# A change to a kernel

A Trainium2 kernel in Tile. Each change is traced through the code before it is run; then its result is given, and at the end why.

## The inputs

From the reference program:

~~~python
D_MODEL = 1024
BATCH = 1
SEQ = 256
DEPTH = 2
N_META = 16
BLOCK_Q = 128
ROPE_THETA = 10000.0
RMS_EPS = 1e-6
DA_HEADS = 8
DA_HEAD_DIM = 64
DSA_HEADS = 16
DSA_HEAD_DIM = 64
IDX_HEADS = 8
IDX_DIM = 64
TOPK_MAX = 256
DSA_QKV = DSA_HEADS * DSA_HEAD_DIM
DSA_SPLITS = [DSA_QKV, 2 * DSA_QKV, 3 * DSA_QKV,
              3 * DSA_QKV + IDX_HEADS * IDX_DIM,
              3 * DSA_QKV + IDX_HEADS * IDX_DIM + IDX_DIM]
DSA_IN_WIDTH = DSA_SPLITS[-1] + IDX_HEADS
ROPE_DIM = 64
BIG_SCORE = 1e30
FFN_HIDDEN = 2816
CONV_WIDTH = 3
N_EVEN = (DEPTH + 1) // 2
N_ODD = DEPTH // 2
D_PLE = 256
D_FF = 2816
EPS = 1e-6
N_NORMS = 5
NEG_BIG = -1e30
F_MIN = 1e-6
LB_MAX = 0.999
A_HEADS = 8
A_HEAD_DIM = 64
A_WIDTH = A_HEADS * A_HEAD_DIM
A_CHUNK = 128
B_HEADS = 4
B_KEY_DIM = 128
B_VAL_DIM = 128
B_KW = B_HEADS * B_KEY_DIM
B_VW = B_HEADS * B_VAL_DIM
B_CHUNK = 64
EVEN_IN = 2 * A_WIDTH + 2 * B_KW + 2 * B_VW
EVEN_OUT = A_WIDTH + B_VW
C_HEADS = 8
C_NOPE = 128
C_ROPE = 64
C_V = 128
def setup_inputs(seed=0):
    out = dict(first_inputs(seed))
    for name, value in second_inputs(seed + 1).items():
        if name != "x":
            out[name + "_2"] = value
    return out
def setup_inputs(seed=0):
    import zlib
    import numpy as np
    out = dict(_drawn_inputs(seed))
    spreads = {}
    factors = {'dsa_norm': 3.073,
     'dsa_idx_k_norm': 4.524,
     'final_norm': 2.771,
     'gmlp_v_norm_2': 8.0,
     'gmlp_b_s_2': 8.0,
     'hgrn_out_norm_2': 8.0,
     'mla_q_a_norm_2': 8.0,
     'mla_kv_a_norm_2': 8.0,
     'mla_q_norm_2': 8.0,
     'mla_k_norm_2': 8.0}
    for name, (base, spread) in spreads.items():
        noise = np.random.default_rng([zlib.crc32(name.encode()), seed]).standard_normal(out[name].shape)
        drawn = base * np.exp(spread * noise) if base else spread * noise
        out[name] = __import__('jax').numpy.asarray(drawn.astype(out[name].dtype))
    for name, factor in factors.items():
        out[name] = (out[name] * factor).astype(out[name].dtype)
    return out
~~~

## The kernel

This version passes the check below. Parts that the changes do not touch are left out, as marked.

~~~python
from contextlib import ExitStack, nullcontext
from functools import wraps
from itertools import chain
import numpy as np
import concourse.bass as bass
from concourse import mybir
F32 = mybir.dt.float32
F32R = mybir.dt.float32r
BF16 = mybir.dt.bfloat16
I32 = mybir.dt.int32
U8 = mybir.dt.uint8
AF = mybir.ActivationFunctionType
OP = mybir.AluOpType
AX = mybir.AxisListType
PSUM = bass.MemoryType.PSUM
NM = 16
TA = 272
TB = 256
NQ = NM - 2
TQ = TA - NQ
KD = 8
# ... lines 22 to 27 left out
def _tiles(w, cols=None, block=1, lead=1):
# ... lines 29 to 31 left out
    if m % 128:
        w = np.concatenate([w, np.zeros((k, 128 - m % 128), w.dtype)], axis=1)
        m = w.shape[1]
    t = w.reshape(k // 128, 128, m // (128 * block), block, 128).transpose(2, 0, 3, 1, 4)
    if lead > 1:
        first = t[:lead].transpose(1, 0, 2, 3, 4).reshape(-1, 128, 128)
        return np.concatenate([first, t[lead:].reshape(-1, 128, 128)], axis=0)
# ... lines 39 to 53 left out
def _group_cols(groups, q, k, v):
    cols = []
    for what, g in map(_step, groups):
        if what == "Q":
            cols += _halves(q + 256 * g, 4) + _halves(k + 256 * g, 4)
        elif what == "V":
            cols += list(range(v + 256 * g, v + 256 * g + 256))
    return cols
def _mla_tiles(d, what, i):
    if what in "KV":
        c = 128 * (what == "V")
        return _tiles(d["mla_w_kv_b_2"][0], [256 * h + c + e for h in range(4 * i, 4 * i + 4) for e in range(128)], 4)
    w = d["mla_w_q_b_2"][0]
    if what == "R":
        return _tiles(w, [192 * h + 128 + e for h in range(8) for e in range(64)], 4)
    return _tiles(w, [192 * i + e for e in range(128)])
def _pairs(a, b):
    k, m = a.shape
    both = np.stack([a.reshape(k, m // 128, 128), b.reshape(k, m // 128, 128)], axis=2)
    return both.reshape(k, 2 * m)
def _pad(w, n):
    return np.concatenate([w, np.zeros((w.shape[0], n - w.shape[1]), w.dtype)], axis=1)
def _plan():
# ... lines 77 to 96 left out
    plan += [
        ("dsa_x", 40, lambda d: _tiles(np.concatenate([
            _pad(d["dsa_w_in"][0][:, 3584:3656], 128),
            d["dsa_w_in"][0][:, _halves(3072, 4) + _halves(3328, 4)]], axis=1), None, 1, 3)),
# ... lines 101 to 105 left out
    plan += [
        ("ev_fq", 64, lambda d: _tiles(np.concatenate([ev(d, 1536, 2048), ev(d, 1024, 1536)], axis=1), None, 1, 3)),
        ("ev_n", 128, lambda d: _tiles(np.concatenate(
            [ev(d, 2048, 2560), ev(d, 512, 1024), ev(d, 2560, 3072), ev(d, 0, 512)], axis=1), None, 4)),
        ("ev_o", 64, lambda d: _tiles(np.roll(d["even_w_out_2"][0], 512, axis=0), None, 1, 3)),
    ]
    plan += glu(0, 1) + pp(0) + ple(0) + pp(1) + glu(1, 0)
    plan += [
        ("ml_in", 48, lambda d: _tiles(np.concatenate([
            d["mla_w_in_2"][0][:, 384:640], _pad(d["mla_w_in_2"][0][:, 640:704], 128),
            d["mla_w_in_2"][0][:, :384]], axis=1), None, 1, 3)),
# ... lines 117 to 124 left out
for _name, _w in (
    ("da_norm", 8), ("dsa_norm", 8), ("ffn_norm", 16), ("final_norm", 8), ("gains", 80), ("conv_w", 264),
    ("conv_b", 88), ("subln", 1), ("idxk", 1), ("lb", 4), ("onorm", 1), ("qa", 3), ("kva", 2), ("lam", 4), ("bs", 8), ("gqk", 2),
):
    COLS[_name] = (_n, _w)
    _n += _w
NCOL = _n
CI, CM, CC, CS, CG, CR, CF, NCST = 0, 128, 256, 528, 800, 1072, 1328, 1360
LINE = 256
TAGS = {"ru": "t0", "s": "t0", "rv": "t1", "z": "t1", "d": "t1", "ra": "t2", "rb_": "t2", "vt": "t3", "sq": "t4",
        "ro0": "t0", "ro1": "t1", "ro2": "t2", "ro3": "t3"}
BUFS = {"t2": 4, "dg": 1}
# ... lines 137 to 143 stand in the diff
    "mla": {"O": -8, "rkv": -30, "T": -15, "rbc": -15, "squares": 80, "rcol": -15, "kr": 50, "rq": -8, "A": -8, "bcast": -50, "K": 30},
    "glu11": {"rbc": -50, "bcast": -30},
    "ple1": {"rcol": -15, "weight": -15},
}
def part(f):
    @wraps(f)
    def moved(self, *a, **k):
        with self.earlier(f.__name__):
            return f(self, *a, **k)
    return moved
def lines(n):
    return -(-n * 4 // LINE) * LINE // 4
class Net:
    def __init__(self, tc, ctx, t, upto=99):
# ... lines 158 to 162 left out
        self.tmp = pool("tmp", 2)
        self.st = pool("st", 6)
# ... lines 165 to 170 left out
        self.pc, self.ps, self.po = [], None, None
# ... lines 172 to 176 left out
        self.held = False
        self.nt = 0
    def earlier(self, what):
        n = EARLIER.get(self.stage, {}).get(what, 0)
        return self.tc.high_priority(n) if n else nullcontext()
    def section(self, what=None):
        self.sec.close()
        if what:
            self.sec.enter_context(self.earlier(what))
    def tt(self, out, a, b, op, eng=None):
        (eng or self.nc.vector).tensor_tensor(out=out, in0=a, in1=b, op=op)
    def t_(self, shape, dt=F32, tag="t", pool=None, line=None):
        self.nt += 1
        pool = pool or self.tmp
        name = f"{tag}_{self.nt}"
        if pool is self.tmp:
            tag = TAGS.get(tag, tag)
        bufs = {"bufs": BUFS[tag]} if pool is self.tmp and tag in BUFS else {}
        if line:
            bufs["align_bytes"] = line
        return pool.tile(shape, dt, name=name, tag=tag, **bufs)
# ... lines 198 to 203 left out
    def sps(self, shape, tag="t"):
        return self.t_(shape, F32, tag, {"t": self.pt, "s": self.ps, "o": self.po}[tag])
    def psum(self, scope, attention, outputs=True):
# ... lines 207 to 209 left out
        self.ps = self.po = None
        self.held = False
        if attention:
            self.ps = pool(f"ps{self.nt}", 2)
        if attention and outputs:
            self.po = pool(f"po{self.nt}", 1)
# ... lines 216 to 218 left out
    def col(self, name, i=0, n=1, p=128, p0=0):
        c = COLS[name][0] + i
        return self.cols[p0:p0 + p, c:c + n]
# ... lines 222 to 230 left out
        self.raw = self.t_([128, G * 128], F32, "raw", self.rawp)
        self.piece(0, min(G, self.left))
    def load_ahead(self):
        now, self.raw = self.raw, self.t_([128, G * 128], F32, "raw", self.rawp)
        self.piece(0, G)
        self.ahead.append(self.raw)
        self.raw = now
# ... lines 238 to 241 left out
    def halves(self):
        q = LINE // 16
        return [self.t_([128, q + GS * 128], F32R, "w" + c, self.spl, LINE // 2)[:, q:] for c in "hl"]
    def ahead_of(self, key):
        self.begin(key)
        for i in (0, GS, 0, GS):
# ... lines 248 to 254 left out
            self.pre.append((h, l))
# ... lines 256 to 282 left out
    def proj(self, x, kt, T):
        p = self.acc()
        for k in range(kt):
            self.mm3(p[:, :T], self.weight(), (x[0][k], x[1][k]), k == 0, k == kt - 1)
        return p[:, :T]
    def projs(self, x, kt, T, n, lead=1, off=None, ready=None):
        off = off or [0] * n
        done = 0
        if lead > 1:
            free = "" if self.held or not self.ps else "sso" if self.po else "ss"
            ps = [self.sps([128, 512], free[i]) if i < len(free) else self.acc() for i in range(lead)]
            for k in range(kt):
                if ready:
                    ready(k)
                for p, f in zip(ps, off):
                    self.mm3(p[:, :T - f], self.weight(), (x[0][k][:, f:], x[1][k][:, f:]), k == 0, k == kt - 1)
            for p, f in zip(ps, off):
                yield p[:, :T - f]
# ... lines 301 to 313 stand in the diff
        if not together:
            for k in range(kt):
                mm(1, k, ws[k])
        return ps
    @part
    def split(self, h, l, src, scale=None):
        nc = self.nc
        if scale is None:
            nc.scalar.copy(out=h, in_=src)
            self.tt(l, src, h.bitcast(F32), OP.subtract)
        else:
            nc.scalar.mul(out=h, in_=src, mul=scale)
# ... lines 326 to 335 stand in the diff
        else:
            v_.tensor_scalar(out=v, in0=ssq, scalar1=plus, scalar2=1.0 / n, op0=OP.add, op1=OP.mult)
        v_.tensor_scalar(out=y.bitcast(I32), in0=v.bitcast(I32), scalar1=-0.5, scalar2=float(0x5F3759DF),
                         op0=OP.mult, op1=OP.add)
        if pooled:
            p = nc.gpsimd
            ts = lambda o, x, s, t: p.tensor_scalar(out=o, in0=x, scalar1=s, scalar2=t, op0=OP.mult, op1=OP.add)
            b = self.t_([128, c], F32, "rsb", self.st)[:k]
            self.tt(a, y, y, OP.mult, p)
            self.tt(a, a, v, OP.mult, p)
            ts(a, a, -0.5 * 0.375, 1.5 * 0.375)
            self.tt(y, a, y, OP.mult, p)
            self.tt(a, y, y, OP.mult, p)
            self.tt(a, a, v, OP.mult, p)
            ts(b, a, 1 / 0.375 ** 2, -10 / 3)
            self.tt(b, b, a, OP.mult, p)
            ts(b, b, 1 / 0.375 ** 2, 5.0)
            self.tt(out, b, y, OP.mult, p)
            return
        self.tt(a, y, y, OP.mult)
        stt(a, a, -0.5 * 0.375, v, OP.mult, OP.mult)
        stt(y, a, 1.5 * 0.375, y, OP.add, OP.mult)
        self.tt(a, y, y, OP.mult)
        stt(a, a, 1 / 0.375 ** 2, v, OP.mult, OP.mult)
        stt(a, a, -10 / 3, a, OP.add, OP.mult)
        stt(out, a, 5.0, y, OP.add, OP.mult)
    @part
    def squares(self, tiles, T, tag="sacc", scale=None, eng=None):
        nc = self.nc
        a = self.t_([128, TA], F32, tag, self.res)[:, :T]
        for k, x in enumerate(tiles):
            q = a if k == 0 else self.t_([128, TA], F32, "sq")[:, :T]
            nc.scalar.activation(out=q, in_=x, func=AF.Square, scale=1.0 if scale is None else scale[k])
# ... lines 369 to 372 left out
    def sums_t(self, a, T):
        n = {TA: 68, TQ: 86, TB: 128}[T]
        p = self.sps([128, T // n])
        a = a if isinstance(a, list) else [a]
        for j in range(T // n):
            for i, b in enumerate(a):
                self.nc.tensor.matmul(p[:n, j:j + 1], b[:, n * j:n * j + n], self.ones[:b.shape[0], :1],
                                      start=i == 0, stop=i == len(a) - 1)
        return p[:n]
    @part
    def rcol(self, a, T, n, tag, pooled=False):
        p = self.sums_t(a, T)
        r = self.t_([128, p.shape[1]], F32, tag, self.res)[:p.shape[0]]
        self.rsqrt(r, p, n, pooled)
        return r
    def diagonal(self, r, T):
        n, c = r.shape[0], r.shape[1]
        d = self.t_([128, T], F32, "dg")[:n].rearrange("p (c t) -> p c t", c=c)
        self.tt(d, self.ident[:n, :n].unsqueeze(1).to_broadcast([n, c, n]),
                r.unsqueeze(2).to_broadcast([n, c, n]), OP.mult)
        return d.rearrange("p c t -> p (c t)")
    def spread(self, d):
        p = self.sps([128, 512])[:, :d.shape[1]]
        self.nc.tensor.matmul(p, self.ones[:d.shape[0]], d, start=True, stop=True)
        return p
    @part
    def bcast(self, r, T):
        return self.spread(self.diagonal(r, T))
    @part
    def rbc(self, a, T, n, tag, pooled=False):
        c = self.rcol(a, T, n, tag + "c", pooled)
        r = self.t_([128, TA], F32, tag, self.res)[:, :T]
        self.nc.vector.tensor_copy(out=r, in_=self.bcast(c, T))
        return r, c
    def operand(self, kt, T, tag="x", pool=None):
        ts = [self.t_([128, kt, lines(T)], F32R, tag + c, pool or self.res, LINE) for c in "hl"]
        return [[t[:, k, :T] for k in range(kt)] for t in ts]
# ... lines 410 to 419 left out
    def setup(self, scope):
        nc, t = self.nc, self.t
        tile = lambda shape, name, dt=F32: self.res.tile(shape, dt, name=name)
        self.ones = tile([128, 128], "ones")
        nc.vector.memset(self.ones, 1.0)
        nc.scalar.activation(out=tile([128, 1], "one"), in_=self.ones[:, :1], func=AF.Exp)
        p = self.sps([128, 512])
        for i in range(12):
            nc.tensor.matmul(p[:, :128], self.ones, self.ones, start=True, stop=True)
# ... lines 429 to 435 left out
        self.raw = self.t_([128, G * 128], F32, "raw", self.rawp)
        self.ahead = [self.raw]
        at = 0
# ... lines 439 to 462 left out
    def rope(self, pool, ps, cr, sr, dst, off=0):
        nc = self.nc
        a, b = ps
        T = TA - off
        cr, sr = cr[:, off:], sr[:, off:]
        out = []
        for x, y, op, nm in ((a, b, OP.subtract, "ra"), (b, a, OP.add, "rb_")):
            u = self.t_([128, TA], F32, "ru")[:, :T]
            v = self.t_([128, TA], F32, "rv")[:, :T]
# ... lines 472 to 475 left out
            out.append(w)
# ... lines 477 to 480 left out
    def v_tile(self, p, r, vn, m):
        vt = self.t_([128, TA], F32, "vt")
        self.tt(vt, p, r, OP.mult)
        q = self.sps([128, 3, 128])
# ... lines 485 to 501 left out
    def weights_t(self, e, wk):
        pa = self.sps([128, 3, 128])
        pb = self.sps([128, 2, 128])
        aT = self.t_([128, 3, 128], F32, "aT", wk)
        bT = self.t_([16, 2, 128], F32, "bT", wk)
# ... lines 507 to 513 left out
    def mix(self, out, w, i, vn, c):
# ... lines 515 to 521 left out
    def out_proj(self, key, o, T, kt=KD, off=0):
        self.begin(key)
        self.held = True
        for m, p in enumerate(self.projs(o, kt, T, KD, 3 if kt == KD else 1)):
            with self.earlier("add"):
                self.tt(self.x[m][:, off:off + T], self.x[m][:, off:off + T], p, OP.add)
    def diff_attention(self, scope):
        nc = self.nc
        pool = scope.enter_context(self.tc.tile_pool(name="da", bufs=1))
        wk = scope.enter_context(self.tc.tile_pool(name="dw", bufs=2))
# ... lines 532 to 536 left out
        first = [next(ps)]
        r, _ = self.rbc([self.squares(self.x[0::2], TA), self.squares(self.x[1::2], TA, "sacc2", None, nc.vector)],
# ... lines 539 to 545 left out
        lp = self.t_([128, 2], F32, "lp", self.st)
        lc = self.col("lam", 0, 4, 64)
        self.tt(lp[:64, 0:1], lc[:, 0:1], lc[:, 1:2], OP.mult)
        self.tt(lp[:64, 1:2], lc[:, 2:3], lc[:, 3:4], OP.mult)
        q = self.sps([128, 2])
        nc.tensor.matmul(q, self.ones[:64, :], lp[:64], start=True, stop=True)
        le = self.t_([128, 2], F32, "le", self.st)
# ... lines 553 to 557 left out
        nc.vector.tensor_scalar(out=g8, in0=self.col("subln"), scalar1=0.8, scalar2=None, op0=OP.mult)
# ... lines 559 to 561 left out
        o = [pool.tile([128, KD, lines(TA)], F32R, name=n, align_bytes=LINE)[:, :, :TA] for n in ("oh", "ol")]
        def norms(po, n, c):
            ss = self.t_([128, c], F32, "oss", self.st)[:n]
            ro = self.t_([128, c], F32, "oro", self.st)[:n]
            sq = self.t_([128, 128], F32, "osq")
# ... lines 567 to 600 left out
        def outputs(g, ws):
            po = self.sps([128, 4, 128], "o")
# ... lines 603 to 642 left out
        def meta_out(h0, p):
# ... lines 644 to 648 left out
            po = self.sps([128, 4, 128], "s")
# ... lines 650 to 661 left out
        p, w, om, on = {}, {}, {}, {}
        for what, i in map(_step, DA):
# ... lines 664 to 697 left out
    def conv_ffn(self, layer, scope):
        nc = self.nc
        pool = scope.enter_context(self.tc.tile_pool(name=f"cf{layer}", bufs=1))
        wk = scope.enter_context(self.tc.tile_pool(name=f"cw{layer}", bufs=2))
        self.psum(scope, False)
        off, TO, pad = (0, TA, 2) if layer == 0 else (NQ, TB, 0)
        T = TA - off
# ... lines 705 to 713 left out
        gs, ready, ps, ys, ss = self.groups(f"up{layer}"), [], {}, {}, {}
        hi = lambda: next(gs, None)
        lo = lambda: ready.extend(next(gs, []))
# ... lines 717 to 725 left out
        def tile(n):
            ps[n] = self.acc()[:, :T]
            for k in range(KD):
                self.mm3(ps[n], ready.pop(0), (x[0][k], x[1][k]), k == 0, k == KD - 1)
# ... lines 730 to 775 left out
    def dsa(self, scope):
        nc = self.nc
        pool = scope.enter_context(self.tc.tile_pool(name="ds", bufs=1))
        wk = scope.enter_context(self.tc.tile_pool(name="sw", bufs=2))
# ... lines 780 to 803 left out
        sq = self.t_([128, TA], F32, "sq")
# ... lines 805 to 856 left out
        sc, es, zs, aTs, bTs, po = {}, {}, {}, {}, {}, {}
# ... lines 858 to 917 left out
        def pairs():
            for g in range(KD + 2):
# ... lines 920 to 930 left out
                if g > 1:
                    self.tt(o[1][:, g - 2, 2:], po.pop(g - 2), o[0][:, g - 2, 2:].bitcast(F32), OP.subtract)
                if 0 < g <= KD:
                    pair_weights(g - 1, *pt)
        def meta(h0):
            s = [self.sps([128, 4, 16], "s")[:2] for _ in range(2)]
# ... lines 937 to 941 left out
            m = self.t_([128, 8], F32, "m0", self.st)[:2]
            z = self.t_([128, 8], F32, "z0", self.st)[:2]
            e = self.t_([128, 8, 16], F32, "e0")[:2]
            bc = lambda v: v.unsqueeze(2).to_broadcast([2, 8, 16])
            for c in range(2):
                mc = m.rearrange("p (h c) -> p h c", c=2)[:, :, c]
                nc.vector.reduce_max(out=mc, in_=s[c], axis=AX.X)
                self.tt(e.rearrange("p (h c) k -> p h c k", c=2)[:, :, c], s[c],
                        mc.unsqueeze(2).to_broadcast([2, 4, 16]), OP.subtract)
            nc.scalar.activation(out=e, in_=e, func=AF.Exp, scale=0.125)
            nc.vector.reduce_sum(out=z, in_=e, axis=AX.X)
# ... lines 953 to 955 left out
        def meta_out(h0, e):
            pt = self.sps([128, 8, 2], "s")[:16]
# ... lines 958 to 961 left out
            po = self.sps([128, 4, 2], "s")
            for i in range(8):
                c = slice(64 * (h0 + i), 64 * (h0 + i) + 64)
                nc.tensor.matmul(po[64 * (i % 2):64 * (i % 2) + 64, i // 2], vn[:16, 0, c], aT[:, i], start=True, stop=True)
            g = slice(h0 // 2, h0 // 2 + 4)
            self.split(o[0][:, g, :2], o[1][:, g, :2], po)
        self.begin("dsa_in")
        ps = self.projs(x, KD, TA, 24, 1, [
            f for what, g in map(_step, DSA) if what in "QV" for f in ([NQ, NQ, 0, 0] if what == "Q" else [0, 0])])
        om = {}
        for what, i in map(_step, DSA):
            if what == "Q":
                for dst, f in ((qT, NQ), (kT, 0)):
                    self.rope(pool, [next(ps), next(ps)], cr, sr, dst[2 * i:2 * i + 2], f)
            elif what == "V":
                for j in range(2):
                    self.v_tile(next(ps), r, vn, 2 * i + j)
            self.section(what)
            if what == "I":
                index(i)
            elif what == "M":
                om[i] = meta(8 * i)
            elif what == "P":
# ... lines 985 to 989 left out
    def gated_rows(self, key, x, h, norm, rest):
        nc, N, LEAD = self.nc, 2 * FT, 2
        gs, ready, ps, ss, done, r = self.groups(key), [], {}, {}, 0, None
        hi = lambda: next(gs, None)
        lo = lambda: ready.extend(next(gs, []))
        def tile(n):
            ps[n] = self.acc()[:, :TB]
            for k in range(KD):
                self.mm3(ps[n], ready.pop(0), (x[0][k], x[1][k]), k == 0, k == KD - 1)
        def steps(n):
            m = n // 2
            if n % 2:
                self.tt(ss[m], ss[m], ps.pop(n), OP.mult)
                return
            if m:
                nc.scalar.copy(out=h[0][m - 1], in_=ss[m - 1])
            if n < N:
                ss[m] = self.t_([128, TA], F32, "s")[:, :TB]
                self.tt(ss[m], ps.pop(n), r, OP.mult)
                nc.scalar.activation(out=ss[m], in_=ss[m], func=AF.Silu)
            if m:
                self.tt(h[1][m - 1], ss[m - 1], h[0][m - 1].bitcast(F32), OP.subtract)
        with self.tc.manual_schedule(engines=self.compute):
            for _ in range(2):
                hi()
                lo()
            for i in range(LEAD):
                ps[i] = self.acc()[:, :TB]
            for k in range(KD):
                for i in range(LEAD):
                    self.mm3(ps[i], ready.pop(0), (x[0][k], x[1][k]), k == 0, k == KD - 1)
                if k % 4 == 3:
                    hi()
                    lo()
            for i, part in enumerate(norm, LEAD):
                r = part()
                hi()
                tile(i)
                lo()
            start = LEAD + len(norm)
            for i in range(start, N):
                hi()
# ... lines 1032 to 1035 left out
                lo()
# ... lines 1037 to 1041 left out
    def glu(self, key, x, r, scope, rest=None):
# ... lines 1043 to 1048 left out
        else:
# ... lines 1050 to 1052 left out
            for m in range(FT):
                pg, pu = next(ps), next(ps)
                self.section("unit")
# ... lines 1056 to 1068 left out
    def first_norm(self):
# ... lines 1070 to 1072 left out
        self.tt(gg, self.col("final_norm", 0, 8), self.col("gains", 0, 8), OP.mult)
# ... lines 1074 to 1077 left out
        for k in range(KD):
            for a, scale in zip(sums, (1.0, self.col("final_norm", k))):
                q = a if k == 0 else self.t_([128, TA], F32, "sq")[:, :TB]
                nc.scalar.activation(out=q, in_=h[k], func=AF.Square, scale=scale)
# ... lines 1082 to 1084 left out
        c2 = self.t_([128, 2], F32, "fc", self.st)
        c = []
        def columns():
            c.append(self.rcol(sums[0], TB, 1024, "rc"))
            v = self.t_([128, 2], F32, "fv", self.st)
            self.tt(v, c[0], self.sums_t(sums[1], TB), OP.mult)
            self.tt(v, v, c[0], OP.mult)
            self.rsqrt(c2, v, 1024)
            self.tt(c2, c2, c[0], OP.mult)
            c.append(self.diagonal(c2, TB))
        def rows():
            nc.vector.tensor_copy(out=r2, in_=self.spread(c[1]))
            return r2
        def residual(k):
            if k == 0:
                nc.vector.tensor_copy(out=r, in_=self.bcast(c[0], TB))
            nc.vector.scalar_tensor_tensor(out=h[k], in0=h[k], scalar=self.col("final_norm", k), in1=r,
# ... lines 1102 to 1104 left out
    def gain(self, layer, j):
        return lambda k: self.col("gains", 40 * layer + 8 * j + k)
    def swiglu(self, layer, j, scope):
        if layer == 0 and j == 0:
            x, r, rest = self.first_norm()
        else:
            rest = None
            x, a = self.next if layer and j == 0 else self.prep(self.gain(layer, 2 * j), TB)
            r, _ = self.rbc(a, TB, 1024, "r")
# ... lines 1114 to 1131 left out
    def last_ple_in(self):
# ... lines 1133 to 1136 left out
        nc.sync.dma_start(out=self.g4.rearrange("p b e -> p (b e)"),
                          in_=self.t["rows"][0:1, 640:1664].to_broadcast([128, 1024]))
    def first_ple(self, scope):
# ... lines 1140 to 1153 left out
        ss, sq, ps, ready = {}, {}, {}, []
        total = self.t_([128, TA], F32, "sacc", self.res)[:, :TB]
        gs = chain(self.groups("pg0"), self.groups("pp1", 4), self.ahead_of("gu10"))
        hi = lambda: next(gs)
        lo = lambda: ready.extend(next(gs))
        LEAD = 4
        def tile(n):
            ps[n] = self.acc()[:, :TB]
# ... lines 1162 to 1175 stand in the diff
            for k in range(2):
                w = ready.pop(0)
                for j in range(2):
# ... lines 1179 to 1184 stand in the diff
            for _ in range(2):
                hi()
                lo()
            for i in range(LEAD):
                ps[i] = self.acc()[:, :TB]
            for k in range(KD):
                for i in range(LEAD):
                    self.mm3(ps[i], ready.pop(0), (x[0][k], x[1][k]), k == 0, k == KD - 1)
# ... lines 1193 to 1237 stand in the diff
            self.rsqrt(c, p, 1024)
            d = self.diagonal(c, TB)
            lo()
            for f in copies:
                f()
            p = self.spread(d)
            hi()
            def add(m):
# ... lines 1246 to 1254 left out
            lo()
# ... lines 1256 to 1259 left out
        self.next = o, self.squares(self.x, TB)
# ... lines 1261 to 1263 left out
    def last_ple(self, scope):
# ... lines 1265 to 1268 left out
        r = self.rcol(a, TB, 1024, "rc")
# ... lines 1270 to 1272 left out
        ss = pool.tile([128, 2, 2], F32, name="ss")
        rr = pool.tile([128, 2, 1], F32, name="rr")
        self.begin("pg1")
        for b in range(2):
            ps = self.proj_n(x, KD, b == 0)
            self.section("unit")
            for j in range(2):
# ... lines 1280 to 1283 left out
                nc.scalar.activation(out=q, in_=mm[:, j, b], func=AF.Square, accum_out=ss[:, j, b:b + 1])
                if b == 0:
                    nc.gpsimd.tensor_scalar(out=ss[:, j, :1], in0=ss[:, j, :1], scalar1=1024e-6, scalar2=None, op0=OP.add)
                self.tt(mg[:, j, b], mm[:, j, b], g[:, b], OP.mult)
            self.section()
        for j in range(2):
            self.rsqrt(rr[:, j], ss[:, j, 1:2], 1024, plus=ss[:, j, 0:1])
            for b in range(2):
                p = self.acc() if j else self.sps([128, 512])
# ... lines 1293 to 1302 left out
    def even(self, scope):
        nc = self.nc
        pool = scope.enter_context(self.tc.tile_pool(name="ev", bufs=1))
        wk = scope.enter_context(self.tc.tile_pool(name="ew", bufs=2))
        self.psum(scope, True, False)
        W = 4 * TB
        big = lambda n, dt=F32: pool.tile([128, W], dt, name=n, align_bytes=LINE)
# ... lines 1310 to 1317 left out
        ws = pool.tile([128, 8, 128], F32, name="ws")
        nc.sync.dma_start(out=ws, in_=self.t["wsT"])
        nc.gpsimd.affine_select(out=ws, in_=ws, pattern=[[0, 8], [1, 128]], base=0, channel_multiplier=-1,
                                compare_op=OP.is_ge, fill=0.0)
        vnb = pool.tile([128, 512], F32, name="vnb")
        nc.sync.dma_start(out=vnb, in_=self.t["rows"][0:1, 0:512].to_broadcast([128, 512]))
        self.section()
        x, a = self.prep(self.gain(0, 1), TB)
        r, rc = self.rbc(a, TB, 1024, "r")
        self.section("lb")
        raw = self.col("lb", 0, 4)
        lb = pool.tile([128, 4], F32, name="lbt")
        ls = self.t_([128, 4], F32, "ls", self.st)
        lz = self.t_([128, 4], F32, "lz", self.st)
# ... lines 1332 to 1343 left out
        for h in range(4):
            p = next(ps)
# ... lines 1346 to 1361 left out
        for h in range(4):
            p = next(ps)
# ... lines 1364 to 1368 left out
        ps = self.proj_n(x, KD)
        for j in range(2):
            with self.earlier("vi"):
                nc.scalar.mul(out=vi[:, j], in_=ps[j], mul=rc[:, j:j + 1])
        sc = pool.tile([128, 8, 128], F32, name="sc")
        nc.gpsimd.memset(sc, 0.0)
        qes = [pool.tile([128, W], F32, name=f"qe{i}") for i in range(2)]
        def level(l):
            ke, qe = self.t_([128, W], F32, "lv", wk), qes[l % 2]
            if l < 3:
                n = 32 >> l
                half = lambda t, i: t.rearrange("p (b s i) -> p b s i", s=2, i=n)[:, :, i]
                ref = half(b, 0)[:, :, n - 1:n].to_broadcast([128, W // (2 * n), n])
                self.tt(half(ke, 1), half(b, 1), ref, OP.subtract)
                self.tt(half(ke, 0), ref, half(b, 0), OP.subtract)
                nc.scalar.activation(out=ke, in_=ke, func=AF.Exp)
                if l < 2:
                    self.tt(qe, q, ke, OP.mult)
                else:
                    self.tt(half(qe, 1), half(q, 1), half(ke, 1), OP.mult)
                self.tt(half(ke, 0), half(k, 0), half(ke, 0), OP.mult)
            else:
                v = b.rearrange("p (b i) -> p b i", i=8)
                self.tt(ke.rearrange("p (b i) -> p b i", i=8), v, v[:, :, 3:4].to_broadcast([128, W // 8, 8]), OP.subtract)
                nc.scalar.activation(out=qe, in_=ke, func=AF.Exp)
                nc.scalar.activation(out=ke, in_=ke, func=AF.Exp, scale=-1.0)
                self.tt(qe, q, qe, OP.mult)
                self.tt(ke, k, ke, OP.mult)
            for a in range(2):
                p = self.sps([128, 4, 128], "s")
                for i in range(4):
                    c = slice(128 * (4 * a + i), 128 * (4 * a + i) + 128)
                    nc.tensor.matmul(p[:, i], ke[:, c], qe[:, c], start=True, stop=True)
                nc.vector.copy_predicated(out=sc[:, 4 * a:4 * a + 4],
                                          mask=mk[:, l:l + 1].to_broadcast([128, 4, 128]), data=p)
        mix = pool.tile([128, 2, 1024], F32, name="mix")
        order = ExitStack()
# ... lines 1406 to 1414 stand in the diff
        nc.scalar.activation(out=d, in_=d, func=AF.Exp)
        self.tt(kd, k, d, OP.mult)
        qx = self.t_([128, W], F32, "qx", pool)
        nc.scalar.activation(out=qx, in_=b, func=AF.Exp)
        self.tt(qx, q, qx, OP.mult)
        ebl = pool.tile([128, 4, 4], F32, name="ebl")
        nc.scalar.activation(out=ebl, in_=b.rearrange("p (h c i) -> p h c i", h=4, i=64)[:, :, :, 63], func=AF.Exp)
        self.section("kn")
        kn = pool.tile([128, 2, 4, 128], F32, name="kn")
        for j in range(2):
            p = self.sps([128, 4, 128])
            for h in range(4):
# ... lines 1427 to 1432 stand in the diff
            p = self.sps([128, 4, 128])
            ro = slice(64 * (c % 2), 64 * (c % 2) + 64)
            for h in range(4):
                nc.tensor.matmul(p[:, h], kn[ro, c // 2, h], vi[ro, c // 2, 128 * h:128 * h + 128], start=True, stop=True)
            if c == 0:
                nc.vector.tensor_copy(out=S[1], in_=p)
            else:
                self.tt(S[c + 1], S[c], ebl[:, :, c:c + 1].to_broadcast([128, 4, 128]), OP.mult)
                self.tt(S[c + 1], S[c + 1], p, OP.add)
        self.section()
        ps_g = self.proj_n(x, KD)
        level(2)
# ... lines 1445 to 1467 stand in the diff
                for c in (2 * j, 2 * j + 1):
                    ro = slice(64 * (c % 2), 64 * (c % 2) + 64)
                    nc.tensor.matmul(p[ro, h], sc[:, 2 * h + j, ro], vi[:, j, 128 * h:128 * h + 128],
                                     start=True, stop=(c == 0))
# ... lines 1472 to 1495 stand in the diff
                t = pool.tile([128, 4, TB], F32R, name=f"mo{tag}", tag=tag, align_bytes=LINE)
                part += [t[:, i] for i in range(4)]
        def out_tiles(k0, k1):
            for k in range(k0, k1):
                p = self.sps([128, TB])
                c = (128 * k + 512) % 1024
# ... lines 1502 to 1508 stand in the diff
            nc.scalar.activation(out=u, in_=ps_u[j], func=AF.Gelu_apprx_tanh, scale=rc[:, j:j + 1])
            self.tt(mix[:, j, :512], mix[:, j, :512], u, OP.mult)
        self.section()
        self.begin("ev_o")
        self.held = True
        for m, p in enumerate(self.projs(mo, KD, TB, KD, 3, None, lambda k: k == 4 and out_tiles(4, 8))):
            with self.earlier("add"):
                self.tt(self.x[m], self.x[m], p, OP.add)
        order.close()
    def sincos(self, pool):
# ... lines 1519 to 1532 left out
        def parts(v):
            out = []
            for bits in (10, 10, 10):
                e = 2.0 ** (np.floor(np.log2(abs(v))) - bits + 1)
                c = float(np.trunc(v / e) * e)
                out.append(c)
# ... lines 1539 to 1555 left out
        nc.scalar.activation(out=self.t_([128, 2], F32, "ex", self.st), in_=cos[:, :, 0], func=AF.Exp)
        return cos, sin
    def mla(self, scope):
        nc = self.nc
        pool = scope.enter_context(self.tc.tile_pool(name="ml", bufs=1))
        wk = scope.enter_context(self.tc.tile_pool(name="mw", bufs=2))
# ... lines 1562 to 1566 left out
        nc.sync.dma_start(out=gq, in_=self.t["rows"][0:1, 512:576].to_broadcast([128, 64]))
        nc.sync.dma_start(out=gk, in_=self.t["rows"][0:1, 576:640].to_broadcast([128, 64]))
        gqk = pool.tile([128, 1], F32, name="gqk")
        self.tt(gqk, self.col("gqk", 0), self.col("gqk", 1), OP.mult)
        tabs = []
        for g, n in ((gq, "q"), (gk, "k")):
            g1, g2 = (g[:, i:i + 32].unsqueeze(1).to_broadcast([128, 2, 32]) for i in (0, 32))
            tabs.append([])
            for i, (u, v) in enumerate(((cos, g1), (sin, g2), (cos, g2), (sin, g1))):
                tabs[-1].append(pool.tile([128, 2, 32], F32, name=f"tab{n}{i}"))
# ... lines 1577 to 1579 left out
        r, _ = self.rbc(a, TB, 1024, "r")
# ... lines 1581 to 1583 left out
        for m, p in enumerate(self.projs(x, KD, TB, 6, 3)):
            self.section("c")
            t = self.t_([128, TB], F32, f"c{m}", pool, LINE)
            self.tt(t, p, r, OP.mult)
            c.append(t)
            i = m if m < 2 else m - 1
            if m != 2:
                self.split(co[0][i], co[1][i], t, self.col("kva", m) if m < 2 else self.col("qa", m - 3))
            self.section("rkv")
            if m == 1:
                rkv = self.rcol(self.squares(c, TB, "sacc2"), TB, 256, "rkv")
            self.section()
        self.section("rq")
        rq = self.rcol(self.squares(c[3:], TB), TB, 384, "rq")
# ... lines 1598 to 1604 left out
        p = self.sps([128, 2, 64])
# ... lines 1606 to 1608 left out
        sq = self.t_([128, 128], F32, "osq")
        for j in range(2):
            nc.scalar.activation(out=sq[:, :64], in_=kr[:, j], func=AF.Square, accum_out=skr[:, j:j + 1])
# ... lines 1612 to 1619 left out
        def sums(out, v, n):
            sq = self.t_([128, 512], F32, "em", wk)
            self.tt(sq, v, v, OP.mult, nc.gpsimd)
            nc.vector.reduce_sum(out=out, in_=sq.rearrange("p (h e) -> p h e", h=n), axis=AX.X)
# ... lines 1624 to 1629 left out
        def keys(b):
            ps = self.proj_n(ckv, 2, tag="s" if b else None)
            self.section("K")
            ss = pool.tile([128, 2, 4], F32, name=f"ssk{b}")
            for j in range(2):
                v = kn[j][:, 512 * b:512 * b + 512]
                nc.scalar.mul(out=v, in_=ps[j], mul=rkv[:, j:j + 1])
                if j == 0:
                    sums(ss[:, j], v, 4)
                for i in range(4 * j):
                    sq = self.t_([128, 128], F32, "osq")
                    nc.scalar.activation(out=sq, in_=ps[j][:, 128 * i:128 * i + 128], func=AF.Square,
                                         scale=rkv[:, j:j + 1], accum_out=ss[:, j, i:i + 1])
            self.section("rk")
            rk[b] = pool.tile([128, 2, 4], F32, name=f"rk{b}")
            self.tt(ss, ss, skr.unsqueeze(2).to_broadcast([128, 2, 4]), OP.add)
            flat = lambda t: t.rearrange("p j h -> p (j h)")
            self.rsqrt(flat(rk[b]), flat(ss), 192)
        def keys_t(b):
            kT[b] = pool.tile([128, 4, 2, 128], F32, name=f"kT{b}")
            for j in range(2):
                r = rk[b][:, j].unsqueeze(2)
                v = kn[j][:, 512 * b:512 * b + 512]
                v4 = v.rearrange("p (h e) -> p h e", h=4)
                self.tt(v4, v4, r.to_broadcast([128, 4, 128]), OP.mult)
                p = self.sps([128, 4, 128])
# ... lines 1656 to 1658 left out
            p = self.sps([128, 2, 2, 128])
            for j in range(2):
                v = kn[j][:, 1024 + 256 * b:1280 + 256 * b]
                self.tt(v.rearrange("p (h e) -> p h e", h=4), kr[:, j:j + 1].to_broadcast([128, 4, 64]),
                        rk[b][:, j].unsqueeze(2).to_broadcast([128, 4, 64]), OP.mult)
# ... lines 1664 to 1667 left out
        def turned(i):
            ps = self.proj_n(cq, 3)
            self.section("R")
            for j in range(2):
# ... lines 1672 to 1674 left out
                rot(qr[j].rearrange("p (h e) -> p h e", h=8), 8,
                    [t[:, j:j + 1].to_broadcast([128, 8, 32]) for t in tabs[0]])
        def turned_t(i):
            for j in range(2):
                p = self.sps([128, 4, 128])
                for i in range(4):
                    self.transpose(p[:, i], qr[j][:, 128 * i:128 * i + 128], 128)
                qrT.append(pool.tile([128, 4, 128], F32, name=f"qrT{j}"))
                nc.scalar.copy(out=qrT[j], in_=p)
        def values(b):
            ps = self.proj_n(ckv, 2, tag=None if b else "s")
# ... lines 1686 to 1688 left out
        def queries(h):
# ... lines 1690 to 1692 left out
            if h % 4 == 0:
                pss[g] = self.sps([128, 2, 4])
            qT[h] = self.t_([128, TB], F32, f"q{h}", pool, LINE)
            nc.vector.tensor_copy(out=qT[h], in_=p)
            sq = self.t_([128, TB], F32, "sq")
            nc.scalar.activation(out=sq, in_=p, func=AF.Square)
            for j in range(2):
                nc.tensor.matmul(pss[g][:, j, h % 4:h % 4 + 1], sq[:, 128 * j:128 * j + 128], self.ones[:, :1],
                                 start=True, stop=True)
        def factors(g):
            f[g] = pool.tile([128, 2, 4], F32, name=f"f{g}")
            self.tt(f[g], pss.pop(g), ssr[:, :, 4 * g:4 * g + 4], OP.add)
            self.tt(f[g], f[g], rq2.unsqueeze(2).to_broadcast([128, 2, 4]), OP.mult)
            f2 = f[g].rearrange("p j h -> p (j h)")
            self.rsqrt(f2, f2, 192)
            self.tt(f[g], f[g], rqs.unsqueeze(2).to_broadcast([128, 2, 4]), OP.mult)
        part = [slice(0, 128), slice(128, 384)]
        def pair(g):
            b = g // 2
            ss = [self.sps([128, 512], "s") if g % 2 else self.acc() for _ in range(2)]
            mm = nc.tensor.matmul
            for j in range(2):
                tq = slice(128 * j, 128 * j + 128)
                outs = [s[:, part[j]] for s in ss]
# ... lines 1717 to 1724 left out
            for c in range(2):
                es[2 * g + c] = softmax(2 * g + c, ss[c])
        def softmax(h, s):
            b, i = h // 4, h % 4
            m = self.t_([128, 2], F32, "m", self.st)
            nm = self.t_([128, 2], F32, "nm", self.st)
            z = self.t_([128, 2], F32, "z", self.st)
            e = self.t_([128, 512], F32, "em", wk)
            for j in range(2):
                nc.vector.reduce_max(out=m[:, j:j + 1], in_=s[:, part[j]], axis=AX.X)
            nc.vector.scalar_tensor_tensor(out=nm, in0=m, scalar=-1.0, in1=f[b][:, :, i], op0=OP.mult, op1=OP.mult)
            for j in range(2):
                nc.scalar.activation(out=e[:, part[j]], in_=s[:, part[j]], func=AF.Exp, scale=f[b][:, j, i:i + 1],
                                     bias=nm[:, j:j + 1], accum_out=z[:, j:j + 1])
# ... lines 1739 to 1751 left out
        def outputs(h, aT):
            po = self.sps([128, TB], "o")
# ... lines 1754 to 1760 left out
        es, ws = {}, {}
        do = {"K": keys, "A": keys_t, "R": turned, "B": turned_t, "V": values, "G": queries, "F": factors}
        for what, i in map(_step, MLA):
# ... lines 1764 to 1790 left out
def _layout(d):
# ... lines 1792 to 1804 left out
    col = lambda v: v.reshape(-1, 128).T
# ... lines 1806 to 1813 left out
    ], axis=1)
# ... lines 1815 to 1864 left out
~~~

## The check

Each version is built for the chip and then run in the instruction-level simulator with its race detector on. The run must end, and the outputs must be finite and agree with the reference within bounds. A version can fail by a data race, a semaphore race, a deadlock, NaN or inf, wrong values, a read of memory that it has not written, or a refusal by the build. The simulator fills memory that was never written with NaN and refuses most reads of bytes that still belong to an earlier tile. Tile gives a tile its slot at its first write; tiles of one tag take their slots in the order in which the code first writes them, while other ready work may be reordered; a deadlock over slots is found when the kernel is built.

## Change 1, to the kernel above

~~~diff
--- before.py
+++ after.py
@@ -137,7 +137,7 @@
 EARLIER = {
     "da": {"rbc": -50, "v_tile": 150, "N": 80, "S": 30, "O": 8, "rcol": 50, "lambda": -150, "squares": 80},
     "dsa": {"v_tile": -150, "rbc": -50, "rope0": -30, "I": 30, "key": 50, "M": 30, "rcol": -50, "sums_t": 30},
-    "even": {"rbc": -50},
+    "even": {"rbc": -50, "bcast": -30},
     "glu01": {"rbc": -80, "bcast": -30, "rcol": 150, "sums_t": -150},
     "ple0": {"add": -30, "sums_t": -30, "weight": 80, "bcast": -80, "unit": -30},
     "glu10": {"rbc": -50, "bcast": -80, "rcol": -30, "weight": -150},
@@ -301,13 +301,15 @@
             done = lead
         for f in off[done:]:
             yield self.proj([[t[:, f:] for t in part] for part in x], kt, T - f)
-    def proj_n(self, x, kt, together=True, tag=None):
+    def proj_n(self, x, kt, together=True, tag=None, between=None):
         ps = [self.sps([128, 512], tag) if tag else self.acc() for _ in range(2)]
         def mm(j, k, w):
             s = slice(128 * j, 128 * j + 128)
             self.mm3(ps[j], (x[0][k][:, s], x[1][k][:, s]), w, k == 0, k == kt - 1)
         ws = []
         for k in range(kt):
+            if between:
+                between(k)
             ws.append(self.weight(4))
             for j in range(2 if together else 1):
                 mm(j, k, ws[k])
@@ -326,10 +328,10 @@
             nc.vector.scalar_tensor_tensor(
                 out=l, in0=src, scalar=scale, in1=h.bitcast(F32), op0=OP.mult, op1=OP.subtract)
     @part
-    def rsqrt(self, out, ssq, n, pooled=False, eps=1e-6, plus=None):
+    def rsqrt(self, out, ssq, n, pooled=False, eps=1e-6, plus=None, st=None):
         nc, v_ = self.nc, self.nc.vector
         k, c = out.shape[0], out.shape[1]
-        v, y, a = (self.t_([128, c], F32, "rs" + q, self.st)[:k] for q in "vya")
+        v, y, a = (self.t_([128, c], F32, "rs" + q, st or self.st)[:k] for q in "vya")
         stt = lambda o, x, s, y, p, q: v_.scalar_tensor_tensor(out=o, in0=x, scalar=s, in1=y, op0=p, op1=q)
         if plus is None:
             v_.tensor_scalar(out=v, in0=ssq, scalar1=1.0 / n, scalar2=eps, op0=OP.mult, op1=OP.add)
@@ -1162,14 +1164,14 @@
             for k in range(KD):
                 self.mm3(ps[n], ready.pop(0), (x[0][k], x[1][k]), k == 0, k == KD - 1)
         def gate(m):
-            ss[m] = self.t_([128, TA], F32, "s")[:, :TB]
+            ss[m] = pool.tile([128, TB], F32, name=f"gs{m}", tag=f"gs{m % 4}")
             self.tt(ss[m], ps.pop(m), r, OP.mult)
             nc.scalar.activation(out=ss[m], in_=ss[m], func=AF.Sigmoid)
         def unit(m):
             self.tt(mm[m], ss.pop(m), pr[:, m], OP.mult)
-            sq[m] = total if m == 0 else pool.tile([128, TB], F32, name=f"sq{m}", tag=f"sq{m if m > 5 else m % 2}")
+            sq[m] = total if m == 0 else pool.tile([128, TB], F32, name=f"sq{m}", tag=f"sq{m if m > 3 else m % 2}")
             nc.scalar.activation(out=sq[m], in_=mm[m], func=AF.Square)
-            if 0 < m < 6:
+            if 0 < m < 4:
                 self.tt(total, total, sq[m], OP.add, nc.gpsimd)
         def second(b):
             p = [self.acc() for _ in range(2)]
@@ -1179,6 +1181,8 @@
                     c = slice(128 * j, 128 * j + 128)
                     self.mm3(p[j], (pk[0][k][:, c], pk[1][k][:, c]), w, k == 0, k == 1)
             return [lambda j=j: nc.scalar.copy(out=self.pr1[:, j, b], in_=p[j]) for j in range(2)]
+        gates = (gate(m) for m in range(KD))
+        units = (unit(m) for m in range(KD))
         g, gn = self.gain(0, 4), self.gain(1, 0)
         o = self.operand(KD, TB)
         with self.tc.manual_schedule(engines=self.compute):
@@ -1193,45 +1197,30 @@
                 if k % 2:
                     hi()
                     lo()
-            c = self.rcol(a, TB, 1024, "rc")
-            tile(4)
-            d = self.diagonal(c, TB)
+                if k == 3:
+                    c = self.rcol(a, TB, 1024, "rc")
+                    d = self.diagonal(c, TB)
+                if k == 6:
+                    q = self.spread(d)
+                    nc.vector.tensor_copy(out=r, in_=q)
+            for n, what in ((4, "ggwgu"), (5, "ugwuu"), (6, "gwu"), (7, "gguuw")):
+                hi()
+                tile(n)
+                for f in what:
+                    if f == "w":
+                        lo()
+                    else:
+                        next(gates if f == "g" else units)
+            next(gates)
+            next(units)
+            copies = second(0)
             hi()
-            lo()
-            nc.vector.tensor_copy(out=r, in_=self.spread(d))
-            tile(5)
-            gate(0)
-            gate(1)
-            hi()
-            unit(0)
-            unit(1)
-            lo()
-            tile(6)
-            gate(2)
-            gate(3)
-            hi()
-            unit(2)
-            unit(3)
-            lo()
-            tile(7)
-            gate(4)
-            gate(5)
-            hi()
-            unit(4)
-            unit(5)
-            lo()
-            gate(6)
-            copies = second(0)
-            gate(7)
-            unit(6)
-            unit(7)
-            hi()
-            for f in copies:
-                f()
             lo()
             hi()
             lo()
-            p = self.sums_t([total, sq[6], sq[7]], TB)
+            for f in copies:
+                f()
+            p = self.sums_t([total] + [sq[m] for m in range(4, KD)], TB)
             copies = second(1)
             hi()
             c = self.t_([128, 2], F32, "rc", self.res)
@@ -1406,9 +1395,8 @@
         order.enter_context(self.tc.manual_schedule(engines={mybir.EngineType.PE}))
         ps_v = self.proj_n(x, KD)
         level(0)
-        level(1)
         self.section("decay")
-        kd = self.t_([128, W], F32, "lv", wk)
+        kd = pool.tile([128, W], F32, name="kd", tag="f", align_bytes=LINE)
         d = kd
         bv = b.rearrange("p (c i) -> p c i", i=64)
         self.tt(d.rearrange("p (c i) -> p c i", i=64), bv[:, :, 63:64].to_broadcast([128, 16, 64]), bv, OP.subtract)
@@ -1427,6 +1415,8 @@
                 s = TB * h + 128 * j
                 self.transpose(p[:, h], kd[:, s:s + 128], 128)
             nc.scalar.copy(out=kn[:, j], in_=p)
+        self.section()
+        level(1)
         self.section("S")
         S = [None] + [pool.tile([128, 4, 128], F32, name=f"S{c}") for c in (1, 2, 3)]
         for c in range(3):
@@ -1445,23 +1435,35 @@
         level(3)
         self.section("av")
         av = pool.tile([128, 2, 512], F32, name="av")
+        ss = pool.tile([128, 2, 8], F32, name="gss")
+        rv = pool.tile([128, 2, 8], F32, name="grv")
         for j in range(2):
             v = av[:, j]
             nc.scalar.activation(out=v, in_=ps_v[j], func=AF.Gelu_apprx_tanh, scale=rc[:, j:j + 1])
             sq = self.t_([128, 512], F32, "gu", wk)
             self.tt(sq, v, v, OP.mult, nc.gpsimd)
-            ss = self.t_([128, 8], F32, "gss", self.st)
-            rv = self.t_([128, 8], F32, "grv", self.st)
-            nc.vector.reduce_sum(out=ss, in_=sq.rearrange("p (h e) -> p h e", h=8), axis=AX.X)
-            self.rsqrt(rv, ss, 64)
+            nc.vector.reduce_sum(out=ss[:, j], in_=sq.rearrange("p (h e) -> p h e", h=8), axis=AX.X)
+        self.rsqrt(rv.rearrange("p j h -> p (j h)"), ss.rearrange("p j h -> p (j h)"), 64, st=pool)
+        for j in range(2):
+            v = av[:, j]
             v3 = v.rearrange("p (h e) -> p h e", h=8)
-            self.tt(v3, v3, rv.unsqueeze(2).to_broadcast([128, 8, 64]), OP.mult)
+            self.tt(v3, v3, rv[:, j].unsqueeze(2).to_broadcast([128, 8, 64]), OP.mult)
             self.tt(v, v, vnb, OP.mult, nc.gpsimd)
         self.section("gate")
         gate = pool.tile([128, 2, 512], F32, name="gate")
         for j in range(2):
             nc.scalar.activation(out=gate[:, j], in_=ps_g[j], func=AF.Silu, scale=rc[:, j:j + 1])
+        self.section("mixed")
+        for j in range(2):
+            p = self.sps([128, 8, 64])
+            for h in range(8):
+                nc.tensor.matmul(p[:, h], ws[:, h], av[:, j, 64 * h:64 * h + 64], start=True, stop=True)
+            self.tt(mix[:, j, :512].rearrange("p (h e) -> p h e", h=8), p,
+                    self.col("bs", 0, 8).unsqueeze(2).to_broadcast([128, 8, 64]), OP.add)
         self.section("out")
+        ss = pool.tile([128, 8], F32, name="hss")
+        ro_ = pool.tile([128, 8], F32, name="hro")
+        po = []
         for j in range(2):
             p = self.acc().rearrange("p (h e) -> p h e", h=4)
             for h in range(4):
@@ -1472,24 +1474,18 @@
                     if c:
                         nc.tensor.matmul(p[ro, h], qx[:, TB * h + 64 * c:TB * h + 64 * c + 64], S[c][:, h],
                                          start=False, stop=True)
-            ss = self.t_([128, 4], F32, "hss", self.st)
-            ro_ = self.t_([128, 4], F32, "hro", self.st)
             sq = self.t_([128, 128], F32, "osq")
             for h in range(4):
-                nc.scalar.activation(out=sq, in_=p[:, h], func=AF.Square, accum_out=ss[:, h:h + 1])
-            self.rsqrt(ro_, ss, 128)
-            w = mix[:, j, 512:]
-            self.tt(w.rearrange("p (h e) -> p h e", h=4), p, ro_.unsqueeze(2).to_broadcast([128, 4, 128]), OP.mult)
-            self.tt(w, w, gate[:, j], OP.mult)
-        self.section("mixed")
+                nc.scalar.activation(out=sq, in_=p[:, h], func=AF.Square, accum_out=ss[:, 4 * j + h:4 * j + h + 1])
+            po.append(p)
+        nc.scalar.activation(out=pool.tile([128, 1], F32, name="gel"), in_=self.ones[:, :1], func=AF.Gelu_apprx_tanh)
+        self.rsqrt(ro_, ss, 128, st=pool)
         for j in range(2):
-            p = self.sps([128, 8, 64])
-            for h in range(8):
-                nc.tensor.matmul(p[:, h], ws[:, h], av[:, j, 64 * h:64 * h + 64], start=True, stop=True)
-            self.tt(mix[:, j, :512].rearrange("p (h e) -> p h e", h=8), p,
-                    self.col("bs", 0, 8).unsqueeze(2).to_broadcast([128, 8, 64]), OP.add)
+            for h in range(4):
+                nc.vector.scalar_tensor_tensor(out=mix[:, j, 512 + 128 * h:640 + 128 * h], in0=po[j][:, h],
+                                               scalar=ro_[:, 4 * j + h:4 * j + h + 1],
+                                               in1=gate[:, j, 128 * h:128 * h + 128], op0=OP.mult, op1=OP.mult)
         self.section()
-        ps_u = self.proj_n(x, KD)
         mo = [[], []]
         for part, tags in zip(mo, (("f", "k"), ("ml", "b"))):
             for tag in tags:
@@ -1502,7 +1498,7 @@
                 for j in range(2):
                     self.transpose(p[:, 128 * j:128 * j + 128], mix[:, j, c:c + 128], 128)
                 self.split(mo[0][k], mo[1][k], p, self.col("onorm") if k < 4 else None)
-        out_tiles(0, 4)
+        ps_u = self.proj_n(x, KD, between=lambda k: k == 6 and out_tiles(0, 4))
         self.section("u")
         for j in range(2):
             u = self.t_([128, 512], F32, "gu", wk)
~~~

### Trace

1. Hunks in order.
- `EARLIER["even"]` gains `"bcast": -30`: priority only.
- `proj_n` gains `between`, called before each weight fetch.
- `rsqrt` gains `st`, the pool for its three scratch tiles.
- `first_ple`: `gate` writes tags `gs0..gs3`; `sq` gets its own tag from m=4; `rcol`, `diagonal` and `spread` move into the lead loop; gates and units become generators; `hi()` moves before `tile(n)`; `copies` run later.
- `even`: `kd` moves from `lv` in `wk` to tag `f` in `pool`; `level(1)` moves behind `kn`.
- `even`: `gss`, `grv`, `hss`, `hro` become pool tiles and a pool tile `gel` is added; one `rsqrt` covers both j; "mixed" precedes "out"; both `po` accumulators stay open together; `out_tiles(0, 4)` runs inside the `ps_u` projection.

2. Gate and unit counts. The strings give n=4 `ggwgu`: gates 0, 1, lo, gate 2, unit 0. n=5 `ugwuu`: unit 1, gate 3, lo, units 2, 3. n=6 `gwu`: gate 4, lo, unit 4. n=7 `gguuw`: gates 5, 6, units 5, 6, lo. The two trailing `next` calls give gate 7 and unit 7. That is 8 of each, so no `StopIteration`. Gate m pops `ps[m]`: gate 4 follows `tile(4)`, gates 5 and 6 run after `tile(7)`, gate 7 after it too. Every unit m follows gate m.

3. Slots of `gs`. Does gate 4 overwrite a live `gs0`? Its previous owner is gate 0, whose last reader is unit 0 at n=4, before gate 4 at n=6. Gate 5 reuses `gs1` after unit 1, gate 6 `gs2` after unit 2, gate 7 `gs3` after unit 3. Each release precedes the next first write in program order, so the manual schedule cannot lock on this tag.

4. Sum of squares. m=0 writes `total`; m=1, 2, 3 use `sq1`, `sq0`, `sq1` and are added on GpSimd; m=4..7 use tags `sq4..sq7` and are not added. `sums_t([total] + [sq[m] for m in range(4, KD)], TB)` takes exactly 4, 5, 6, 7. For j=0 and 1 there are five matmuls with `start` at i=0 and `stop` at i=4. All eight squares are counted once. `sq3` reuses `sq1` after m=1's add.

5. `r` before use. `rcol` and `diagonal` at k=3 produce `d`; `spread` at k=6 and the `tensor_copy` fill `r` before gate 0. Their sums land in `sps` banks, separate tiles from the four open `acc` tiles, so their start flag cannot clear another group's bits (the Trainium skill's PSUM page limits that clearing to the bank and quadrants written). The `dg` tag has one buffer; the next `diagonal` comes after this `spread`.

6. Weight stream. The old code between the lead loop and `second(0)` had four `hi` and four `lo`; the new loop has four of each. After `second(0)` the order is hi, lo, hi, lo in both. Each `tile(n)` still precedes the `lo` of its turn, so `ready` holds as many weights as before at each pop. Could `hi` before `tile(n)` want a split slot still held by the tile's weights? With groups of eight, the two starting groups and four in the loop give six groups, 32 of 48 weights consumed, two groups live; `hi` then claims a third or waits for `tile(4)`'s PE reads. That PE work does not need the new group. `gated_rows` has the same shape: two plus two groups, 16 of 32 consumed, then `hi()`, `tile(i)`, `lo()` under the same `manual_schedule`, with two live groups there as well. The pool is not shown in size, but the live count is equal.

7. PSUM in `first_ple`. The old order ran `tile(5)` before gate 0, six accumulators live. The new order has five at `tile(4)`, then three gates leave two. At `tile(7)`: gates 0..4 are done, so 5, 6, 7 are live. `second(0)` adds two with none of the eight left. Demand falls.

8. Space. `first_ple` grows by `gs0..3` and `sq4`, `sq5`: six tiles of 1 KiB, 6 KiB per partition. The total cannot be formed from the printed lines. `even` adds a few tiles of 32 to 64 bytes and drops four tags from `st`.

9. `kd` on tag `f`. `kd` is `[128, W]` F32, W=1024, 4096 bytes; `mo`'s `f` tile is `[128, 4, 256]` F32R, also 4096. Order of first writes: the earlier `f`, `kd`, `mo` `f`. Does anything after "decay" read the earlier `f`? The printed lines from there read `b`, `q`, `k`, `sc`, `qx`, `kn`, `S`, `vi`, none `f`; its making is left out. `kd`'s last readers are the `kn` transposes, long before `out_tiles(0, 4)` writes `mo` `f`, so no cycle appears.

10. `level(1)` after `kn`. PE order becomes level 0, `kn` transposes, level 1, S. `qes[1]` is written by level 1 and then level 3; `qes[0]` by level 0 in full, then level 2's half. Levels keep their order 0, 1, 2, 3, so the half that level 2 leaves unwritten still holds level 0's finite data. `lv` loses one user, which only eases its two slots.

11. Batched `rsqrt`. `ss[:, j]` for j=0, 1 fills all 16 columns of `gss` before the flat read; `rv[:, j]` is read with the matching shape. In "out", `accum_out=ss[:, 4*j+h]` fills columns 0..7 before `self.rsqrt(ro_, ss, 128, st=pool)`. Its tags `rsv`, `rsy`, `rsa` in a one-buffer pool are used first with 16 columns, then 8; the first call's last op reads `y` and `a` without needing the second call. Do two tiles bound to the Python name `ss` collide? They carry different names, `gss` and `hss`; existing `qes` and `S` lists need name-distinct slots in the same one-buffer pool, so names separate them.

12. New operands. `scalar_tensor_tensor` takes one tensor from PSUM (`po[j][:, h]`), a `[128, 1]` SBUF scalar and SBUF `gate`; the Trainium skill's PSUM rule allows one PSUM tensor input to VectorE. Slices `512+128h:640+128h` and `128h:128h+128` are both 128 wide. `gel` is written and never read, from initialized `ones`.

13. Accumulators in `even`. `ps_v` and `ps_g` already occupy four `acc` tiles in sequence; `po` takes two after Gelu and Silu read those, and neither read depends on later PE work. `ps_u` may wait for `po`'s readers, which need no PE work after the "out" matmuls. No circular wait.

14. `between`. At k=6 `out_tiles(0, 4)` covers c = 512, 640, 768, 896, the half written by the new fused product; it does not need `ps_u`. Its transposes go to `sps` banks while `ps_u` stays open in other tiles. The other half, c = 0..384, waits for k=4 of `ev_o`, after the `u` product. "mixed" writes `mix[:, j, :512]` before that product and reads `av` and `ws`, both written earlier.

15. Forecast. No fault has surfaced. The riskiest new access is `kd` in the `f` slot; it closes on `kd`'s last reads in the `kn` transposes and on the absence of `f` in printed later reads. The residual risks are the 6 KiB growth in `first_ple` and the unseen slot counts for `hi` before `tile`, which `gated_rows` matches. A pass is expected.

Verdict before the run: it passes the check (chance of passing: 83 in 100).

### Result

The version passed the check. It also gave the right result on a Trainium2 chip.

## Why change 1 passed

A near version deadlocked:

~~~text
DeadlockException: Deadlock detected!
Tile s_2262_15218 (needed by I-15219, InstTensorTensor from kernel.py::187) is waiting for a slot of tag 't0' of pool 'tmp' (bufs=2); all of that tag's slots are held by s_2260_15211, s_2261_15214.
Tile raw_2288_15402 (needed by I-15403, InstDMACopy from kernel.py::239) is waiting for a slot of tag 'raw' of pool 'raw' (bufs=3); all of that tag's slots are held by raw_2256_15181, raw_2267_15267, raw_2280_15365.
If the tiles on a line above must be live at the same time, raise bufs= for their tag or give some of them another tag.
  line 1857, in kernel: build(nc, arrays)
  line 1849, in build: with tile.TileContext(nc) as tc:
~~~

From that version to this one:

~~~diff
--- before.py
+++ after.py
@@ -1165,5 +1165,5 @@
                 self.mm3(ps[n], ready.pop(0), (x[0][k], x[1][k]), k == 0, k == KD - 1)
         def gate(m):
-            ss[m] = self.t_([128, TA], F32, "s")[:, :TB]
+            ss[m] = pool.tile([128, TB], F32, name=f"gs{m}", tag=f"gs{m % 4}")
             self.tt(ss[m], ps.pop(m), r, OP.mult)
             nc.scalar.activation(out=ss[m], in_=ss[m], func=AF.Sigmoid)
~~~

The riskiest place is the new gate order in `first_ple`. The string `"ggwgu"` runs gates 0, 1 and 2 before unit 0, so three gate tiles are live at once. The removed code ran two gates, then two units, so two slots were enough. The line that keeps the new order right is `ss[m] = pool.tile([128, TB], F32, name=f"gs{m}", tag=f"gs{m % 4}")`: four tags, so gate 2 has its own slot, and gate 4 takes `gs0` only after unit 0 has read it.

The near version kept `self.t_([128, TA], F32, "s")`. `TAGS` turns `"s"` into `"t0"`, and `pool("tmp", 2)` gives two slots. The message matches: `s_2262_15218` waits for `t0` while `s_2260_15211` and `s_2261_15214` hold it. The counter in the names makes these three consecutive tiles of `t_`, which fits gates 2, 0 and 1, and the one line that differs changes only the gate tile. Unit 0, the last reader of the first tile, comes after gate 2 on the vector engine, under `manual_schedule(engines=self.compute)`, so the wait cannot end. The engine list is left out; that it holds Vector is likely. The `raw` line is likely a consequence: loads pile up behind compute that has stopped.

The deciding rule comes from the message and the code: with n slots, a further first write needs an earlier release.

The trace in hindsight. Steps 2 and 3 decided it: step 2 lists gates 0, 1, 2 before unit 0, and step 3 shows each `gs` slot released before its next first write. Recounted: eight gates, eight units, at most three gate tiles live, four tags. Neither step counts that peak against two slots of `t0`, and step 15 ranks `kd` in the `f` slot above it; the near run shows the gate tiles were the fragile place.

Step 6 takes groups of eight, a size left out, and steps 8, 9 and 13 rest partly on left-out lines. The pass settles those doubts for this version: the 6 KiB growth fits, `hi()` before `tile(n)` does not lock, and `f` and the accumulators hold.

To carry over. When a change reorders producers and consumers under a manual schedule, count the tiles of each tag that are live at the widest point and compare with that tag's slots, following any tag renaming.
